# Two-layer trunk of feed-forward blocks and a pooling, attention and state-space mixer

A Trainium2 kernel in Tile, and a series of changes to it. Each change is traced through the code, then its result is given.

The kernel keeps the activations of 288 tokens in SBUF and streams most weights from HBM in slabs of eight 128 by 128 tiles. `Stream` loads each slab into a `raw` tile, rounds it to a `whi` tile on ScalarE, and forms the remainder `wlo` on VectorE or GpSimd, so that `mm3` builds one product from three matmuls in a PSUM bank. The `take` that begins a slab calls `tick`, which keeps loads and splits ahead of use and calls `step`. `step` walks the list `self.work` in order: it lowers an item's delay by one or, at zero, emits the generator's next segment. Delays thus fix the order in which the side work is emitted around the matmuls, while semaphores are generated from tile accesses and slots pass on when the last accessor of a tile is done.

## The inputs

The reference program's inputs, by name, type and shape:

~~~text
x_prompt: float32 [1, 256, 1024]
x_sample: float32 [8, 4, 1024]
mem_prompt: float32 [1, 256, 1024]
state_pool: float32 [2, 8, 15, 512]
state_conv: float32 [2, 8, 3, 2048]
state_ssm: float32 [2, 8, 16, 64, 128]
cache_mem_k: float32 [2, 8, 256, 4, 128]
cache_mem_v: float32 [2, 8, 256, 4, 128]
ffn1_norm: float32 [2, 1024]
ffn1_w_gate: float32 [2, 1024, 2816]
ffn1_w_up: float32 [2, 1024, 2816]
ffn1_w_down: float32 [2, 2816, 1024]
mix_norm: float32 [2, 1024]
w_in: float32 [2, 1024, 7184]
gate_bias: float32 [2, 3072]
pool_w: float32 [2, 4, 128, 128]
pool_scale: float32 [2, 512]
conv_w: float32 [2, 4, 2048]
conv_b: float32 [2, 2048]
dt_bias: float32 [2, 16]
a_log: float32 [2, 16]
d_skip: float32 [2, 16]
ssm_norm: float32 [2, 1024]
mem_norm: float32 [2, 1024]
w_mem_k: float32 [2, 1024, 512]
w_mem_v: float32 [2, 1024, 512]
w_br_pool: float32 [2, 512, 1024]
w_br_ssm: float32 [2, 1024, 1024]
w_br_mem: float32 [2, 512, 1024]
w_o: float32 [2, 1024, 1024]
ffn2_norm: float32 [2, 1024]
ffn2_w_gate: float32 [2, 1024, 2816]
ffn2_w_up: float32 [2, 1024, 2816]
ffn2_w_down: float32 [2, 2816, 1024]
final_norm: float32 [1024]
~~~

## The kernel

This version passes the check below. Parts that the changes do not touch are left out, as marked.

~~~python
from contextlib import ExitStack
import concourse.bass as bass
import concourse.tile as tile
from concourse import mybir
from concourse._compat import with_exitstack
F32 = mybir.dt.float32
F32R = mybir.dt.float32r
AF = mybir.ActivationFunctionType
ALU = mybir.AluOpType
AX = mybir.AxisListType
PSUM = bass.MemoryType.PSUM
L, D, P = 2, 1024, 128
KC = D // P
TP, TS, T = 256, 32, 288
DB, DL = 8, 4
DFF = 2816
FC = DFF // P
NM = 256
EPS = 1e-6
SLAB = 8
N_TILES = L * (2 * 3 * FC * KC + 56 * KC + 2 * 4 * KC + (4 + 8 + 4) * KC + KC * KC)
N_SLABS = N_TILES // SLAB
C_POOL, C_Z, C_XBC, C_DT, C_Q, C_G = 0, 512, 1536, 3584, 3600, 4112
V_F1, V_MIX, V_F2, V_MEM, V_SSM, V_PS, V_GB, V_CW, V_CB, V_DS, V_DT, V_AL = (
    0, 8, 16, 24, 32, 40, 44, 68, 132, 148, 156, 172)
V_N = 188
V_FIN = L * V_N
V_TOT = V_FIN + 8
K_ID, K_M3, K_SL, K_SM, K_SS, K_BM, K_SEL, K_IC = 0, 128, 512, 640, 672, 704, 712, 728
K_PAR, K_PM = K_IC + 64, K_IC + 192
K_TOT = K_PM + 8
H = 16
POOL_W = (2, 4, 8, 16)
UC = 15 + TP + DB * (15 + DL)
CC = 3 + TP + DB * (3 + DL)
def group_order(tiles, cuts):
    for a, b in zip((0,) + cuts[:-1], cuts):
        for t in tiles:
            for k in range(a, b):
                yield t, k
FIRST = (KC - 2, KC)
def ffn_groups(which):
    g, u, d = (f"ffn{which}_w_{x}" for x in ("gate", "up", "down"))
    yield "up", (0, 1), [(g, 0), (u, 0), (g, P), (u, P)], FIRST
    for c in range(2, FC):
        yield "up", (c,), [(g, c * P), (u, c * P)], (KC,)
    cuts = tuple(range(4, FC, 4)) + (FC,)
    for m in range(0, KC, 2):
        yield "down", (m, m + 1), [(d, m * P), (d, m * P + P)], cuts
def mixer_groups():
    def w(kind, c, base, n=KC):
        return kind, (c,), [("w_in", base + c * P)], (n,)
    yield "q", (0, 1, 2, 3), [("w_in", C_Q + c * P) for c in range(4)], FIRST
    for c in list(range(8, 16)) + list(range(8)):
        yield w("xbc", c, C_XBC)
    for c in range(4):
        yield w("u", c, C_POOL)
    for c in range(8):
        yield w("z", c, C_Z)
    for br, name, n in ((0, "w_br_pool", 4), (2, "w_br_mem", 4), (1, "w_br_ssm", KC)):
        for c in range(KC + 2):
            if c < KC:
                yield w(f"g{br}", c, C_G + br * D)
            if c >= 2:
                yield f"b{br}", (c - 2,), [(name, (c - 2) * P)], (n,)
    yield "o", (0, 1, 2, 3), [("w_o", c * P) for c in range(4)], FIRST
    for c in range(4, 8):
        yield "o", (c,), [("w_o", c * P)], (KC,)
def weight_plan():
    plan = []
    for i in range(L):
        for h in range(4):
            plan += [("w_mem_k", i, k * P, h * P) for k in range(KC)]
        for k in range(KC):
            plan += [("w_mem_v", i, k * P, c * P) for c in range(4)]
    for i in range(L):
# ... lines 77 to 81 left out
class Stream:
    def __init__(self, nc, raw_pool, split_pool, wpack):
        self.nc, self.raw_pool, self.split_pool, self.wpack = nc, raw_pool, split_pool, wpack
        self.pos = 0
        self.loaded, self.his, self.split_ = {}, {}, {}
        self.n_loaded = self.n_hi = self.n_lo = 0
        self.work = []
        self.pool_share = 0
    def load_to(self, n):
        while self.n_loaded <= min(n, N_SLABS - 1):
            raw = self.raw_pool.tile([P, SLAB * P], F32, tag="raw", name="raw")
            self.nc.sync.dma_start(out=raw, in_=self.wpack[self.n_loaded])
            self.loaded[self.n_loaded] = raw
            self.n_loaded += 1
    def split_to(self, n_hi, n_lo):
        nc = self.nc
        while self.n_hi <= min(n_hi, N_SLABS - 1):
            hi = self.split_pool.tile([P, SLAB * P], F32R, tag="whi", name="whi", bufs=4)
            nc.scalar.activation(out=hi, in_=self.loaded[self.n_hi], func=AF.Copy)
            self.his[self.n_hi] = hi
            self.n_hi += 1
        while self.n_lo <= min(n_lo, N_SLABS - 1):
            n = self.n_lo
            lo = self.split_pool.tile([P, SLAB * P], F32R, tag="wlo", name="wlo", bufs=3)
            eng = nc.gpsimd if self.pool_share and n % self.pool_share == 0 else nc.vector
            eng.tensor_tensor(out=lo, in0=self.loaded.pop(n), in1=self.his[n].bitcast(F32), op=ALU.subtract)
            self.split_[n] = (self.his.pop(n), lo)
            self.n_lo += 1
    def take(self, n=1):
        s, j = divmod(self.pos, SLAB)
        if j == 0:
            self.split_.pop(s - 1, None)
            self.tick(s)
        assert j + n <= SLAB
        self.pos += n
        hi, lo = self.split_[s]
        return hi[:, j * P:(j + n) * P], lo[:, j * P:(j + n) * P]
    def tick(self, s):
        self.load_to(s + 5)
        self.split_to(s + 1, s + 1)
        self.step()
        self.split_to(s + 3, s + 2)
    def step(self):
        for item in list(self.work):
            if item[0] > 0:
                item[0] -= 1
            elif next(item[1], item) is item:
                self.work.remove(item)
    def start(self, gen, delay=0):
        item = [delay, gen]
        self.work.append(item)
        return item
    def finish(self, items=None):
        for item in list(self.work if items is None else items):
            if item in self.work:
                LATE.append((self.pos, item[1].__name__, item[0]))
                for _ in item[1]:
                    pass
                self.work.remove(item)
LATE = []
@with_exitstack
def trunk_kernel(ctx, tc, wpack, xT, memT, vecs, consts, wdt, wpool, hpool, hconv, h0T, kT, vC,
                 o_y, o_pool, o_conv, o_ssm_p, o_ssm_s, o_mk, o_mv):
    nc = tc.nc
    V, A, G, PE = nc.vector, nc.scalar, nc.gpsimd, nc.tensor
    cp = ctx.enter_context(tc.tile_pool(name="cp", bufs=1))
    rawp = ctx.enter_context(tc.tile_pool(name="rawp", bufs=4))
    splp = ctx.enter_context(tc.tile_pool(name="splp", bufs=3))
    up = ctx.enter_context(tc.tile_pool(name="up", bufs=30))
    k4 = ctx.enter_context(tc.tile_pool(name="k4", bufs=5))
    tp = ctx.enter_context(tc.tile_pool(name="tp", bufs=10))
    t2 = ctx.enter_context(tc.tile_pool(name="t2", bufs=4))
    sp = ctx.enter_context(tc.tile_pool(name="sp", bufs=1))
    rp = ctx.enter_context(tc.tile_pool(name="rp", bufs=2))
    pp_ = ctx.enter_context(tc.tile_pool(name="pp", bufs=7, space=PSUM))
    ctx.enter_context(tc.manual_schedule())
    def unit(name, dt=F32):
        return up.tile([P, 2, T], dt, tag="u", name=name)
    def tmp(name, cols=T, parts=P, dt=F32):
        return tp.tile([P, 384], dt, tag="t", name=name)[:parts, :cols]
    def wide(name, parts=P, cols=512, dt=F32):
        return t2.tile([P, 512], dt, tag="t2", name=name)[:parts, :cols]
    def bank(name):
        return pp_.tile([P, 512], F32, tag="b", name=name)
    def sum_bank(name):
        return pp_.tile([P, 512], F32, tag="a", name=name, bufs=1)
    def blocks(name):
        us = [unit(f"{name}{j}") for j in range(2)]
        for u in us:
            G.memset(u, 0.0)
        return us
    def block_fill(us, srcs, copy):
        for u, src in zip(us, srcs):
            copy(u.rearrange("p a (b s) -> p a b s", b=DB)[:, :, :, 0:DL], src.rearrange("p a (b t) -> p a b t", b=DB))
    def block(us, j, b):
        return chunk(us, j)[:, TS * b:TS * b + TS]
    def tt(out, a, b, op, eng=None):
        (eng or V).tensor_tensor(out=out, in0=a, in1=b, op=op)
    def ts(out, a, s1, op0, s2=None, op1=None):
        if op1 is None:
            V.tensor_scalar(out=out, in0=a, scalar1=s1, scalar2=None, op0=op0)
        else:
            V.tensor_scalar(out=out, in0=a, scalar1=s1, scalar2=s2, op0=op0, op1=op1)
    def stt(out, a, s, b, op0, op1):
        V.scalar_tensor_tensor(out=out, in0=a, scalar=s, in1=b, op0=op0, op1=op1)
    def mm(out, lhsT, rhs, start=True, stop=True):
        PE.matmul(out, lhsT=lhsT, rhs=rhs, start=start, stop=stop)
    def act(out, a, func, **kw):
        A.activation(out=out, in_=a, func=func, **kw)
    W = Stream(nc, rawp, splp, wpack)
    vec = cp.tile([P, V_TOT], F32, name="vec")
    con = cp.tile([P, K_TOT], F32, name="con")
# ... lines 194 to 199 left out
    x = cp.tile([P, KC, T], F32, name="x")
    def col(i, off, c):
        k = i * V_N + off + c
        return vec[:, k:k + 1]
    def hi_of(hi, src, scale=None):
        if scale is None:
            act(hi, src, AF.Copy)
        else:
            act(hi, src, AF.Copy, scale=scale)
    def lo_of(lo, src, hi, scale=None):
        if scale is None:
            tt(lo, src, hi.bitcast(F32), ALU.subtract)
        else:
            stt(lo, src, scale, hi.bitcast(F32), ALU.mult, ALU.subtract)
    def mm3(out, w, xh, xl, first, last):
        mm(out, w[0], xh, first, False)
        mm(out, w[0], xl, False, False)
        mm(out, w[1], xh, False, last)
    def chunk(units, c):
        return units[c // 2][:, c % 2, :]
    def products(tiles, cuts, xs):
        ps = [bank("ps") for _ in tiles]
        for j, k in group_order(range(len(tiles)), cuts):
            mm3(ps[j][:, :T], W.take(), chunk(xs[0], k), chunk(xs[1], k), k == 0, k == cuts[-1] - 1)
        return ps
# ... lines 225 to 231 left out
    def rstd_cols(accs, starts, width, name):
# ... lines 233 to 238 left out
        v = sp.tile([P, 12], F32, tag="rs_v", name="rs_v", bufs=2)[:, :n]
        ts(v, ps[:, :n], 1.0 / width, ALU.mult, EPS, ALU.add)
        r = sp.tile([P, 12], F32, tag="rs_r", name="rs_r", bufs=2)[:, :n]
        act(r, v, AF.Sqrt)
        V.reciprocal(out=r, in_=r)
        t = sp.tile([P, 12], F32, tag="rs_t", name="rs_t", bufs=2)[:, :n]
        tt(t, r, r, ALU.mult)
        tt(t, t, v, ALU.mult)
        ts(t, t, -0.5, ALU.mult, 1.5, ALU.add)
        tt(r, r, t, ALU.mult)
        return r
    TOK = (0, P, T - P)
    def spread(r):
        ps = bank("ps_spread")
        mm(ps[:, 0:P], r[:, 0:1].to_broadcast([P, P]), ident)
        mm(ps[:, P:TP], r[:, 1:2].to_broadcast([P, P]), ident)
        mm(ps[:, TP:T], r[:, 2:3].to_broadcast([P, P]), ident[:, P - TS:P])
        return ps
    class Norm:
        def __init__(self, name, gain):
            self.xh = [unit(f"{name}h{j}", F32R) for j in range(KC // 2)]
            self.xl = [unit(f"{name}l{j}", F32R) for j in range(KC // 2)]
            self.acc = rp.tile([P, T], F32, tag="acc", name="acc", bufs=1)
            self.R = rp.tile([P, T], F32, tag="R", name="R_" + name)
            self.gain = gain
        def add(self, c):
            hi_of(chunk(self.xh, c), x[:, c, :], self.gain(c))
            square(self.acc, x[:, c, :], c == 0)
        def add_lo(self, c):
            lo_of(chunk(self.xl, c), x[:, c, :], chunk(self.xh, c), self.gain(c))
        def finish(self):
            r = rstd_cols([self.acc], TOK, D, "norm")
            yield
            ps = spread(r)
            act(self.R, ps[:, :T], AF.Copy)
            yield
        def xs(self):
            return self.xh, self.xl
    def x_update(cs, pss, norm, scale=None):
        for c, ps in zip(cs, pss):
            if scale is None:
                tt(x[:, c, :], ps[:, :T], x[:, c, :], ALU.add)
            else:
                stt(x[:, c, :], ps[:, :T], scale, x[:, c, :], ALU.mult, ALU.add)
            if norm:
                norm.add(c)
# ... lines 285 to 298 left out
    Rm = cp.tile([P, NM], F32, name="Rm")
    rv = cp.tile([P, 2], F32, name="rv")
    sel2 = cp.tile([48, H], F32R, name="sel2")
# ... lines 302 to 332 left out
    def mem_out(i, kps, h, ksb):
        yield
        tt(ksb[:, h, :], kps[:, :NM], Rm, ALU.mult)
        if h == 3:
            yield
            nc.sync.dma_start(out=o_mk[i], in_=ksb)
    def mem_out_v(i, pss, vsb):
        for m in range(2):
            ts(vsb[:, m, :], pss[m], rv[:, m:m + 1], ALU.mult)
        yield
        nc.sync.dma_start(out=o_mv[i], in_=vsb)
    mem_split(0, range(KC))
    W.split_to(1, 1)
    mn = W.start(mem_norm())
    n0 = Norm("n0", lambda c: col(0, V_F1, c))
    for i in range(L):
        mh, ml = mhl[i]
        ksb = k4.tile([P, 4, NM], F32, tag="k4", name="ksb")
# ... lines 351 to 358 left out
        vsb = k4.tile([P, 2, 512], F32, tag="k4", name="vsb")
# ... lines 360 to 405 left out
    def mixer(i, cur, nxt):
        hc = sp.tile([P, 16, DB, 3], F32, tag="hc", name="hc")
        nc.sync.dma_start(out=hc, in_=hconv[i])
        co = sp.tile([P, 16, 27], F32, tag="co", name="co")
        wd = sp.tile([P, KC, 16], F32, tag="wd", name="wd")
        nc.sync.dma_start(out=wd, in_=wdt[i])
        wdh = sp.tile([P, KC, 16], F32R, tag="wdh", name="wdh")
        wdl = sp.tile([P, KC, 16], F32R, tag="wdl", name="wdl")
        hi_of(wdh, wd)
        lo_of(wdl, wd, wdh)
        wp_ = sp.tile([P, 4, P], F32, tag="wp", name="wp")
        nc.sync.dma_start(out=wp_, in_=wpool[i])
        hp = sp.tile([P, 4, DB, 15], F32, tag="hp", name="hp")
        nc.sync.dma_start(out=hp, in_=hpool[i])
        def seg(ap):
            return ap.rearrange("p (b t) -> p b t", b=DB)
        xh, xl = cur.xs()
        bc = [unit(f"bc{j}") for j in range(4)]
        xsu = [unit(f"xs{j}") for j in range(4)]
        zu, ub, qu = [], [], []
        def conv(c, ps):
            buf, a = tmp("cbuf", CC), tmp("cacc", CC)
# ... lines 428 to 434 left out
            n = CC - 3
            ts(a[:, :n], buf[:, :n], col(i, V_CW, c), ALU.mult)
            for k in range(1, 4):
                stt(a[:, :n], buf[:, k:k + n], col(i, V_CW, 16 * k + c), a[:, :n], ALU.mult, ALU.add)
            yield
            dst = chunk(xsu, c) if c < 8 else chunk(bc, c - 8)
            act(dst[:, :TP], a[:, :TP], AF.Silu, bias=col(i, V_CB, c))
            act(seg(dst[:, TP:T]), seg(a[:, 3 + TP:CC])[:, :, 0:4], AF.Silu, bias=col(i, V_CB, c))
            if c == 7:
                nc.sync.dma_start(out=o_conv[i], in_=co)
        nst = sp.tile([48, TP], F32R, tag="nst", name="nst")
        nac = sp.tile([H, T], F32, tag="nac", name="nac")
        nact = sp.tile([P, 3, H], F32, tag="nact", name="nact")
        dtt = sp.tile([P, 3, H], F32, tag="dtt", name="dtt")
        wt = sp.tile([P, 3, H], F32, tag="wt", name="wt")
        b01 = sp.tile([P, H], F32, tag="b01", name="b01")
        Ms = sp.tile([TS, H, TS], F32, tag="Ms", name="Ms")
        Eb = sp.tile([P, 8, TS], F32, tag="Eb", name="Eb")
        Ee = sp.tile([P, DB, H], F32, tag="Ee", name="Ee")
        cbm = sp.tile([P, 4, 384], F32, tag="cbm", name="cbm")
        Bt = sp.tile([P, 2, 512], F32, tag="Bt", name="Bt")
        Bst = sp.tile([96, 512], F32R, tag="Bst", name="Bst")
        yoff = sp.tile([P, 8, TS], F32, tag="yoff", name="yoff")
        ysm = sp.tile([P, 8, TS], F32, tag="ysm", name="ysm")
        xss, xst, yo, cm = [], [], [], []
        CH = ((0, P), (P, P), (TP, TS))
        def B_(g):
            return chunk(bc, g)
        def C_(g):
            return chunk(bc, 4 + g)
        def dt_work(ps_dt):
            dtr = tmp("dtr", T, H)
            tt(dtr, ps_dt[:H, :T], cur.R[:H], ALU.mult)
            S = [P, 3, H]
            v, e, s, q2, p_, la = (sp.tile(S, F32, tag=f"dt{k}", name=f"dt{k}") for k in range(6))
# ... lines 470 to 473 left out
            for j, (a, n) in enumerate(CH):
                PE.transpose(pt[:n, j * H:(j + 1) * H], dtr[:, a:a + n], ident[:H, :H])
            bias = vec[:, i * V_N + V_DT:i * V_N + V_DT + H]
            tt(v[:, 0:2], pt[:, :2 * H].rearrange("p (a h) -> p a h", a=2),
               bias.unsqueeze(1).to_broadcast([P, 2, H]), ALU.add)
            tt(v[:TS, 2, :], pt[:TS, 2 * H:3 * H], bias[:TS], ALU.add)
            stt(e, v, -1.0, v, ALU.mult, ALU.min)
            act(e, e, AF.Exp)
            ea = sp.tile([P, H], F32, tag="ea", name="ea")
            act(ea, vec[:, i * V_N + V_AL:i * V_N + V_AL + H], AF.Exp)
            yield
            ts(s, e, 2.0, ALU.add)
            V.reciprocal(out=s, in_=s)
            tt(s, s, e, ALU.mult)
            tt(q2, s, s, ALU.mult)
            ts(p_, q2, 1.0 / 15.0, ALU.mult)
            for k in (13, 11, 9, 7, 5, 3):
                stt(p_, p_, 1.0 / k, q2, ALU.add, ALU.mult)
            stt(p_, p_, 1.0, s, ALU.add, ALU.mult)
            ts(v, v, 0.0, ALU.max)
            stt(dtt, p_, 2.0, v, ALU.mult, ALU.add)
            tt(la, dtt, ea.unsqueeze(1).to_broadcast(S), ALU.mult)
            yield
            ph = bank("ps_nac")
            mm(ph[:H, 0:P], la[:, 0, :], tri)
            mm(ph[:H, P:TP], la[:, 1, :], tri)
            mm(ph[:H, TP:T], la[:TS, 2, :], smk)
            pw = bank("ps_suf")
            mm(pw[:, 0:H], slt, la[:, 0, :])
# ... lines 503 to 505 left out
            mm(pw[:, 3 * H:4 * H], ones, la[:, 1, :], False, True)
            act(nst[0:H, :], ph[:H, :TP], AF.Copy)
            V.tensor_copy(out=nac, in_=ph[:H, :T])
            tt(nst[32:32 + H, :], nac[:, :TP], nst[0:H, :].bitcast(F32), ALU.subtract)
            act(wt[:, 0, :], pw[:, 3 * H:4 * H], AF.Exp, scale=-1.0)
            act(wt[:, 1, :], pw[:, H:2 * H], AF.Exp, scale=-1.0)
            act(wt[:TS, 2, :], pw[:TS, 2 * H:3 * H], AF.Exp, scale=-1.0)
            ts(b01, pw[:, 0:H], -1.0, ALU.mult)
            ex = tmp("dex", TS, H)
            act(ex, nac[:, TP:T], AF.Exp, scale=-1.0)
            bd = tmp("dbd", P, H)
            rb = wide("rbd", H)
# ... lines 518 to 530 left out
            mm(pe[:, 256:384], ones[:H, :], bd)
            pr = bank("ps_rb")
            mm(pr[:TS, :], ones[:H, :TS], rb)
            V.tensor_copy(out=nact[:, 0:2].rearrange("p a h -> p (a h)"), in_=pt[:, :2 * H])
            V.tensor_copy(out=nact[:TS, 2], in_=pt[:TS, 2 * H:3 * H])
            yield
            V.tensor_copy(out=Eb.rearrange("p a t -> p (a t)"), in_=pe[:, :256])
            V.tensor_copy(out=Ee.rearrange("p b h -> p (b h)"), in_=pe[:, 256:384])
            tt(Ms, nact[:TS, 2, :].unsqueeze(2).to_broadcast([TS, H, TS]),
               pr[:TS, :].rearrange("p (h t) -> p h t", h=H), ALU.subtract)
            ts(Ms, Ms, 0.0, ALU.min)
            act(Ms, Ms, AF.Exp)
        def cb_work():
            def products_of(gs):
# ... lines 545 to 551 left out
            def masked(todo):
                for g, ps in todo:
                    tt(cbm[:, g, :], ps[:, :384], con[:, K_M3:K_M3 + 384], ALU.mult)
            def turned(j):
                a, n = CH[j]
                pb = bank("ps_bt")
                for g in range(4):
                    PE.transpose(pb[:n, g * P:(g + 1) * P], B_(g)[:, a:a + n], ident)
                return pb
# ... lines 561 to 572 left out
            act(Bst[TS:2 * TS], pb[:TS], AF.Copy)
            tt(Bst[2 * TS:], pb[:TS], Bst[0:TS].bitcast(F32), ALU.subtract)
            cs = tmp("cbs", 4 * TS, TS)
            cs3 = cs.rearrange("p (g t) -> p g t", g=4)
# ... lines 577 to 584 left out
        def xss_work():
            cm.extend(blocks("cm"))
            block_fill(cm, [u[:, :, TP:T] for u in bc[2:]], G.tensor_copy)
            px = [bank("ps_xs0"), bank("ps_xs1")]
            for p in range(8):
                PE.transpose(px[p // 4][:TS, (p % 4) * P:(p % 4 + 1) * P], chunk(xsu, p)[:, TP:T], ident)
            yield
            xw = [wide("xsw", TS) for q in range(2)]
            for q in range(2):
                xss.append(unit(f"xss{q}").rearrange("p a t -> p (a t)")[:TS, :512])
                xst.append(unit(f"xst{q}", F32R).rearrange("p a t -> p (a t)")[:96, :512])
                xs3 = xss[q].rearrange("p (h d) -> p h d", h=8)
                tt(xs3, px[q][:TS, :].rearrange("p (h d) -> p h d", h=8),
                   dtt[:TS, 2, 8 * q:8 * q + 8].unsqueeze(2).to_broadcast([TS, 8, 64]), ALU.mult)
                tt(xw[q].rearrange("p (h d) -> p h d", h=8), xs3,
                   wt[:TS, 2, 8 * q:8 * q + 8].unsqueeze(2).to_broadcast([TS, 8, 64]), ALU.mult, G)
            yield
            for q in range(2):
                act(xst[q][0:TS], xw[q], AF.Copy)
                act(xst[q][2 * TS:], xw[q], AF.Copy)
                tt(xst[q][TS:2 * TS], xw[q], xst[q][0:TS].bitcast(F32), ALU.subtract)
        def sample_state(b):
            hb = k4.tile([P, D], F32, tag="k4", name="hb")
            nc.sync.dma_start(out=hb, in_=h0T[i, b])
            yield
            bm = wide("bm", 96, 512, F32R)
            ts(bm, Bst.bitcast(F32), con[:96, K_BM + b:K_BM + b + 1], ALU.mult)
            yield
            if b == 0:
                yo.append(sum_bank("ps_yo"))
            for g in range(4):
                mm(yo[0][TS * g:TS * g + TS, :256], block(cm, g, b), hb[:, g * 256:(g + 1) * 256], b == 0, b == DB - 1)
            h3 = hb.rearrange("p (h d) -> p h d", h=H)
            tt(h3, h3, Ee[:, b, :].unsqueeze(2).to_broadcast([P, H, 64]), ALU.mult, G)
            pu = [bank("ps_up0"), bank("ps_up1")]
            for g in range(4):
                mm(pu[g // 2][:, (g % 2) * 256:(g % 2 + 1) * 256], bm[:, g * P:(g + 1) * P],
                   xst[g // 2][:, (g % 2) * 256:(g % 2 + 1) * 256])
            yield
            if b == DB - 1:
                ysb = wide("ysb", P, 256)
                act(ysb, yo[0][:, :256], AF.Copy)
            for q in range(2):
                tt(hb[:, q * 512:(q + 1) * 512], hb[:, q * 512:(q + 1) * 512], pu[q], ALU.add)
            yield
            nc.sync.dma_start(out=o_ssm_s[i, b], in_=hb)
            if b == DB - 1:
                pt = bank("ps_yot")
                for j in range(2):
                    PE.transpose(pt[:, j * P:(j + 1) * P], ysb[:, j * P:(j + 1) * P], ident)
                yield
                Y4, E4 = (v.rearrange("p (g j) t -> p j g t", j=2) for v in (yoff, Eb))
                tt(Y4, pt[:, :256].rearrange("p (j g t) -> p j g t", j=2, g=4), E4, ALU.mult)
        def pair(p):
            g = p // 2
            px, prow = bank("ps_x"), bank("ps_row")
            for j in range(2):
                PE.transpose(px[:, j * P:(j + 1) * P], chunk(xsu, p)[:, j * P:(j + 1) * P], ident)
            for j in range(2):
                mm(prow[:, j * TP:(j + 1) * TP], sel2[:, 2 * p + j:2 * p + j + 1].to_broadcast([48, P]), nst)
            yield
            xd, xw = tmp("xd", TP), tmp("xw", TP)
            xd4 = xd.rearrange("p (t h d) -> p t h d", t=2, h=2)
            E = [tmp("E0", 384), tmp("E1", 384)]
            for j in range(2):
                h = 2 * p + j
                for t_ in range(2):
                    ts(E[j][:, TP * t_:TP * t_ + P], prow[:, j * TP + t_ * P:j * TP + (t_ + 1) * P], nact[:, t_, h:h + 1],
                       ALU.subtract, 0.0, ALU.max)
            for j in range(2):
                h = 2 * p + j
                act(E[j][:, P:TP], prow[:, j * TP + P:(j + 1) * TP], AF.Exp, scale=-1.0, bias=b01[:, h:h + 1])
                ed = E[j].rearrange("p (a t) -> p a t", a=3)[:, 0:3:2, :]
                act(ed, ed, AF.Exp, scale=-1.0)
            hs = slice(2 * p, 2 * p + 2)
            tt(xd4, px[:, :TP].rearrange("p (t h d) -> p t h d", t=2, h=2),
               dtt[:, 0:2, hs].unsqueeze(3).to_broadcast([P, 2, 2, 64]), ALU.mult)
            tt(xw.rearrange("p (t h d) -> p t h d", t=2, h=2), xd4,
               wt[:, 0:2, hs].unsqueeze(3).to_broadcast([P, 2, 2, 64]), ALU.mult, G)
            yield
            for j in range(2):
                tt(E[j], E[j], cbm[:, g, :], ALU.mult)
            yield
            py = bank("ps_y")
            def half(k, c, n, src, first, last):
                for j in range(2):
                    mm(py[64 * j:64 * j + 64, c:c + P], xd[:, k * P + 64 * j:k * P + 64 * j + 64],
                       E[j][:, src:src + P], first, last)
            half(0, 0, P, 0, True, True)
            half(0, P, P, P, True, False)
            half(1, P, P, TP, False, True)
            for j in range(2):
                h = 2 * p + j
                mm(py[64 * j:64 * j + 64, TP:T], xss[h // 8][:, (h % 8) * 64:(h % 8 + 1) * 64], Ms[:, h, :])
            mm(py[:, 320:448], xw[:, 0:P], Bt[:, 0, g * P:(g + 1) * P], True, False)
            mm(py[:, 320:448], xw[:, P:TP], Bt[:, 1, g * P:(g + 1) * P], False, True)
            yield
            yc, st = tmp("yc", TP), tmp("st", P)
            xp, zp = chunk(xsu, p), chunk(zu, p)
            stt(yc, xp[:, :TP], col(i, V_DS, p), py[:, :TP], ALU.mult, ALU.add)
            stt(ysm[:, p, :], xp[:, TP:T], col(i, V_DS, p), py[:, TP:T], ALU.mult, ALU.add)
            act(st, py[:, 320:448], AF.Copy)
            tt(zp[:, :TP], zp[:, :TP], yc, ALU.mult)
            yield
            nc.sync.dma_start(out=o_ssm_p[i, p], in_=st)
        ysh, ysl = [], []
        gacc = [None] * 4
        def sample_y():
            tt(ysm, ysm, yoff, ALU.add)
            for g in range(4):
                zs = zu[g][:, :, TP:T]
                tt(zs, zs, ysm[:, 2 * g:2 * g + 2, :], ALU.mult)
                gacc[g] = tmp("gacc")
                for j in range(2):
                    square(gacc[g], zu[g][:, j, :], j == 0)
                if g % 2:
                    yield
        def group_norm():
            r = rstd_cols(gacc, TOK, D // 4, "gn")
            yield
            ps = [spread(r[:, 3 * g:3 * g + 3]) for g in range(2)]
            yield
            for half in range(2):
                nx = []
                for j in range(2):
                    g = 2 * half + j
                    Rg = tmp("Rg")
                    act(Rg, ps[j][:, :T], AF.Copy)
                    tt(zu[g], zu[g], Rg.unsqueeze(1).to_broadcast([P, 2, T]), ALU.mult)
                    if half == 0:
                        nx.append(spread(r[:, 3 * g + 6:3 * g + 9]))
                    ysh.append(unit(f"ysh{g}", F32R))
                    ysl.append(unit(f"ysl{g}", F32R))
                    for c in range(2):
                        hi_of(ysh[g][:, c, :], zu[g][:, c, :], col(i, V_SSM, 2 * g + c))
                yield
                ps = nx
                for g in (2 * half, 2 * half + 1):
                    for c in range(2):
                        lo_of(ysl[g][:, c, :], zu[g][:, c, :], ysh[g][:, c, :], col(i, V_SSM, 2 * g + c))
        yph, ypl = [], []
        po = sp.tile([P, 4, DB + 1, 15], F32, tag="po", name="po")
        def pool_mix(g, ps):
# ... lines 728 to 743 left out
            d = tmp("pd")
            stt(d[:, :TP], at[:, 15:15 + TP], 1.0 / w, u[:, 15:15 + TP], ALU.mult, ALU.subtract)
            stt(seg(d[:, TP:T]), seg(at[:, 15 + TP:UC])[:, :, 15:19], 1.0 / w, us[:, :, 15:19], ALU.mult, ALU.subtract)
            f = tmp("pf", 16)
            tt(f[:, :w - 1], at[:, 15:14 + w], con[:, K_IC + 16 * g:K_IC + 16 * g + w - 1], ALU.mult)
            tt(d[:, :w - 1], f[:, :w - 1], u[:, 15:14 + w], ALU.subtract)
            yield
            pq = bank("ps_pool")
# ... lines 752 to 755 left out
        def softmax(ps, n):
            sc = P ** -0.5
            mx = sp.tile([P, 2], F32, tag="mx", name="mx", bufs=4)
            sm = sp.tile([P, 2], F32, tag="sm", name="sm", bufs=4)
            pr = wide("pr")
            V.tensor_reduce(out=mx[:, :n], in_=ps[:, :n * 256].rearrange("p (a m) -> p a m", a=n), axis=AX.X, op=ALU.max)
            ts(mx[:, :n], mx[:, :n], -sc, ALU.mult)
            for a in range(n):
                act(pr[:, a * 256:(a + 1) * 256], ps[:, a * 256:(a + 1) * 256], AF.Exp, scale=sc, bias=mx[:, a:a + 1],
                    accum_out=sm[:, a:a + 1])
            yield
            V.reciprocal(out=sm[:, :n], in_=sm[:, :n])
            for a in range(n):
                ts(pr[:, a * 256:(a + 1) * 256], pr[:, a * 256:(a + 1) * 256], sm[:, a:a + 1], ALU.mult)
            return pr
        ym, ymh, yml = [], [], []
        qm, pm, sc_, av = [], [], [], []
        def q_blocks():
            qm.extend(blocks("qm"))
            block_fill(qm, [u[:, :, TP:T] for u in qu], G.tensor_copy)
            yield
        def scores(b):
            kb = k4.tile([P, 4, NM], F32, tag="k4", name="kb")
            nc.sync.dma_start(out=kb, in_=kT[i, b])
            yield
            yield
            if b == 0:
                sc_.append(sum_bank("ps_s"))
            for h in range(4):
                mm(sc_[0][TS * h:TS * h + TS, :NM], block(qm, h, b), kb[:, h, :], b == 0, b == DB - 1)
        def sample_weights():
            pr = yield from softmax(sc_[0], 1)
            for m in range(2):
                pm.append(blocks(f"pm{m}"))
            yield
            pt = bank("ps_pt")
            for m in range(2):
                PE.transpose(pt[:, m * P:(m + 1) * P], pr[:, m * P:(m + 1) * P], ident)
            yield
            for m in range(2):
                block_fill(pm[m], [pt[:, m * P + u_ * 64:m * P + u_ * 64 + 64].rearrange("p (a t) -> p a t", a=2)
                                   for u_ in range(2)], lambda o, v: act(o, v, AF.Copy))
        def values(b):
            vb = k4.tile([P, 2, 512], F32, tag="k4", name="vb")
            nc.sync.dma_start(out=vb, in_=vC[i, b])
            yield
            yield
            if b == 0:
                av.append(sum_bank("ps_av"))
            for m in range(2):
                for h in range(4):
                    mm(av[0][TS * h:TS * h + TS, :P], block(pm[m], h, b), vb[:, m, h * P:(h + 1) * P],
                       b == 0 and m == 0, b == DB - 1 and m == 1)
            if b == DB - 1:
                yield
                ys = tmp("ysv", P)
                act(ys, av[0][:, :P], AF.Copy)
                yield
                pt = bank("ps_avt")
                PE.transpose(pt[:, :P], ys, ident)
                yield
                for u_ in range(2):
                    V.tensor_copy(out=ym[u_][:, :, TP:T], in_=pt[:, u_ * 64:u_ * 64 + 64].rearrange("p (a t) -> p a t", a=2))
        kv = []
        def load_prompt_kv():
            kp = k4.tile([P, 4, NM], F32, tag="k4", name="kp")
            nc.sync.dma_start(out=kp, in_=o_mk[i])
            vp = k4.tile([P, 2, 512], F32, tag="k4", name="vp")
            nc.sync.dma_start(out=vp, in_=o_mv[i])
            kv.extend((kp, vp))
            yield
        def prompt_head(h):
            ps = bank("ps_sp")
            for t_ in range(2):
                mm(ps[:, t_ * NM:(t_ + 1) * NM], chunk(qu, h)[:, t_ * P:(t_ + 1) * P], kv[0][:, h, :])
            yield
            pr = yield from softmax(ps, 2)
            yield
            pt = bank("ps_ptp")
            for m in range(2):
                for t_ in range(2):
                    PE.transpose(pt[:, m * 256 + t_ * P:m * 256 + (t_ + 1) * P],
                                 pr[:, t_ * 256 + m * P:t_ * 256 + (m + 1) * P], ident)
            yield
            pp = wide("pp")
            act(pp, pt, AF.Copy)
            yield
            pv = bank("ps_pv")
            for m in range(2):
                mm(pv[:, :TP], kv[1][:, m, h * P:(h + 1) * P], pp[:, m * 256:(m + 1) * 256], m == 0, m == 1)
            yield
            V.tensor_copy(out=chunk(ym, h)[:, :TP], in_=pv[:, :TP])
# ... lines 848 to 855 left out
        def silu_z():
            for g in range(4):
                act(zu[g], zu[g], AF.Silu)
            yield
        def copy_r(dst, ps):
            tt(dst, ps[:, :T], cur.R, ALU.mult)
            yield
        gates, parts = {}, []
        def gate(br, c, ps, dst):
            tt(dst, ps[:, :T], cur.R, ALU.mult)
            act(dst, dst, AF.Sigmoid, bias=col(i, V_GB, br * 8 + c))
            yield
        def merge(br, c, ps):
            g = gates.pop((br, c))
            if br == 0:
                tt(chunk(parts, c), ps[:, :T], g, ALU.mult)
                yield
                return
            m_ = tmp("mg")
            tt(m_, ps[:, :T], g, ALU.mult)
            if br == 2:
                tt(chunk(parts, c), chunk(parts, c), m_, ALU.add, G)
                yield
                return
            tt(m_, chunk(parts, c), m_, ALU.add)
            hi_of(chunk(mgh, c), m_)
            lo_of(chunk(mgl, c), m_, chunk(mgh, c))
            yield
        mgh, mgl = [], []
        norm = None
        items = {}
        for kind, cs, tiles, cuts in mixer_groups():
            c = cs[0]
            if kind == "q":
                items["qm"] = W.start(q_blocks(), 6)
                items["sc"] = [W.start(scores(b), 4 + b) for b in range(DB)]
                items["sw"] = W.start(sample_weights(), 15)
                items["kv"] = W.start(load_prompt_kv(), 25)
                items["va"] = [W.start(values(b), 19 + b) for b in range(DB)]
                items["ph"] = [W.start(prompt_head(h), 28 + 2 * h) for h in range(4)]
                ym.extend(unit(f"ym{j}") for j in range(2))
            if kind == "u" and c == 0:
                W.pool_share = 0
                items["xss"] = W.start(xss_work(), 3)
                items["ss"] = [W.start(sample_state(b), 8 + 2 * b) for b in range(DB)]
                items["pairs"] = [W.start(pair(p), 12 + 7 * p // 4) for p in range(8)]
                items["yo"] = W.start(sample_y(), 29)
                items["gn"] = W.start(group_norm(), 32)
            if kind == "z" and c == 0:
                W.finish(items["conv"])
            if kind == "g2" and c == 0:
                items["ms"] = W.start(mem_split_out(), 0)
            if kind == "b0" and c == 0:
                W.finish(items["pool"])
                parts.extend(unit(f"part{j}") for j in range(4))
            if kind == "b2" and c == 0:
                W.finish([items["ms"]])
            if kind == "b1" and c == 0:
                W.finish([*items["pairs"], items["yo"], items["gn"]])
                mgh.extend(unit(f"mgh{j}", F32R) for j in range(4))
                mgl.extend(unit(f"mgl{j}", F32R) for j in range(4))
            xs = {"b0": (yph, ypl), "b2": (ymh, yml), "b1": (ysh, ysl), "o": (mgh, mgl)}.get(kind, (xh, xl))
            if kind == "o" and c == 0:
                W.step()
            ps = products(tiles, cuts, xs)
            if kind == "xbc":
                items.setdefault("conv", []).extend(W.start(conv(cc, p_), j) for j, (cc, p_) in enumerate(zip(cs, ps)))
                if c == 15:
                    items["cb"] = W.start(cb_work(), 2)
            elif kind == "z":
                if c % 2 == 0:
                    zu.append(unit(f"z{c // 2}"))
                W.start(copy_r(chunk(zu, c), ps[0]))
                if c == 7:
                    W.start(silu_z(), 1)
            elif kind == "u":
                u = unit(f"ub{c}").rearrange("p a t -> p (a t)")[:, :UC]
                ub.append(u)
                G.memset(u[:, 0:15], 0.0)
                G.tensor_copy(out=seg(u[:, 15 + TP:UC])[:, :, 0:15], in_=hp[:, c])
                if c % 2 == 0:
                    yph.append(unit(f"yph{c // 2}", F32R))
                    ypl.append(unit(f"ypl{c // 2}", F32R))
                items.setdefault("pool", []).append(W.start(pool_mix(c, ps[0])))
            elif kind == "q":
                qu.extend(unit(f"q{j}") for j in range(2))
                for c, p_ in zip(cs, ps):
                    W.start(copy_r(chunk(qu, c), p_), c // 2)
                ps_dt = bank("ps_dt")
                for k in range(KC):
                    mm3(ps_dt[:16, :T], (wdh[:, k, :], wdl[:, k, :]), chunk(xh, k), chunk(xl, k), k == 0, k == KC - 1)
                items["dt"] = W.start(dt_work(ps_dt))
                W.pool_share = 2
            elif kind[0] == "g":
                br = int(kind[1])
                gates[br, c] = tmp("gate")
                W.start(gate(br, c, ps[0], gates[br, c]))
            elif kind[0] == "b":
                W.start(merge(int(kind[1]), c, ps[0]))
            else:
                if norm is None:
                    norm = Norm(*nxt)
                W.start(x_update(cs, ps, norm))
        return norm
    cur = n0
    for i in range(L):
        cur = ffn(i, 1, cur, ("n1", lambda c, i=i: col(i, V_MIX, c)))
        cur = mixer(i, cur, ("n2", lambda c, i=i: col(i, V_F2, c)))
        cur = ffn(i, 2, cur, ("n0", lambda c, i=i: col(i + 1, V_F1, c)) if i + 1 < L else None)
    W.finish()
    acc = rp.tile([P, T], F32, tag="acc", name="facc", bufs=1)
# ... lines 967 to 969 left out
    R = rp.tile([P, T], F32, tag="R", name="Rf")
    ps = spread(r)
    act(R, ps[:, :T], AF.Copy)
    for c in range(KC):
        o = tmp("yo")
        stt(o, x[:, c, :], vec[:, V_FIN + c:V_FIN + c + 1], R, ALU.mult, ALU.mult)
        nc.sync.dma_start(out=o_y[:, c, :], in_=o)
_OUTS = [
# ... lines 978 to 985 left out
def _constants():
# ... lines 987 to 994 left out
    c[:96, K_BM:K_BM + DB] = np.tile(np.kron(np.eye(DB), np.ones((DL, 1))), (3, 1))
    c[:H, K_SEL:K_SEL + H] = np.eye(H)
    c[32:32 + H, K_SEL:K_SEL + H] = np.eye(H)
    c[:H, K_PAR:K_PAR + P] = np.tile(np.kron(np.eye(2), np.ones((1, 64))), (8, 1))
# ... lines 999 to 1002 left out
def _layout(inp):
    import numpy as np
    def cat(*a):
        return np.ascontiguousarray(np.concatenate(a, axis=-1))
    def cols(v):
        return v.reshape(-1, P).T
# ... lines 1009 to 1021 left out
    out["wdt"] = np.ascontiguousarray(
        inp["w_in"][:, :, C_DT:C_DT + 16].reshape(L, KC, P, 16).transpose(0, 2, 1, 3))
    out["wpool"] = np.ascontiguousarray(inp["pool_w"].transpose(0, 2, 1, 3))
    out["hpool"] = np.ascontiguousarray(inp["state_pool"].reshape(L, DB, 15, 4, P).transpose(0, 4, 3, 1, 2))
# ... lines 1026 to 1031 left out
def _pack(inp, plan):
    import numpy as np
    buf = np.empty((N_SLABS, P, SLAB * P), np.float32)
    for k, (name, layer, r, c) in enumerate(plan):
        j = (k % SLAB) * P
        buf[k // SLAB, :, j:j + P] = inp[name][layer][r:r + P, c:c + P]
    return buf
# ... lines 1039 to 1056 left out
def kernel(**inputs):
    import numpy as np
    import concourse.bacc as bacc
    from concourse.bass_utils import run_bass_kernel_spmd
    inp = {k: np.asarray(v) for k, v in inputs.items()}
    nc = bacc.Bacc("TRN2", target_bir_lowering=False, num_devices=1)
    arrays = _layout(inp)
    args = [nc.dram_tensor("wpack", (N_SLABS, P, SLAB * P), F32, kind="ExternalInput").ap()]
    for name, a in arrays.items():
        args.append(nc.dram_tensor(name, a.shape, F32, kind="ExternalInput").ap())
    for name, shape in _OUTS:
        args.append(nc.dram_tensor(name, shape, F32, kind="ExternalOutput").ap())
# ... lines 1069 to 1074 left out
~~~

## The check

Each version is built for the chip and then run in the instruction-level simulator with its race detector on. The run must end, and the outputs must be finite and agree with the reference within bounds. A version can fail by a data race (a PSUM bank conflict among them), a semaphore race, a deadlock, NaN or inf, wrong values, a read of memory that it has not written, or a refusal by the build. The simulator fills memory that was never written with NaN and refuses most reads of bytes that still belong to an earlier tile. Tile gives a tile its slot at its first write; tiles of one tag take their slots in the order in which the code first writes them, while other ready work may be reordered; a deadlock over slots is found when the kernel is built.

## Change 1, to the kernel above

This one passes the check and is taken as given; later changes start from it.

~~~diff
--- before.py
+++ after.py
@@ -117,10 +117,9 @@
         hi, lo = self.split_[s]
         return hi[:, j * P:(j + n) * P], lo[:, j * P:(j + n) * P]
     def tick(self, s):
+        self.split_to(s + 3, s + 2)
         self.load_to(s + 5)
-        self.split_to(s + 1, s + 1)
         self.step()
-        self.split_to(s + 3, s + 2)
     def step(self):
         for item in list(self.work):
             if item[0] > 0:
@@ -648,12 +647,11 @@
             E = [tmp("E0", 384), tmp("E1", 384)]
             for j in range(2):
                 h = 2 * p + j
+                pr = prow[:, j * TP:(j + 1) * TP]
                 for t_ in range(2):
-                    ts(E[j][:, TP * t_:TP * t_ + P], prow[:, j * TP + t_ * P:j * TP + (t_ + 1) * P], nact[:, t_, h:h + 1],
-                       ALU.subtract, 0.0, ALU.max)
-            for j in range(2):
-                h = 2 * p + j
-                act(E[j][:, P:TP], prow[:, j * TP + P:(j + 1) * TP], AF.Exp, scale=-1.0, bias=b01[:, h:h + 1])
+                    ts(E[j][:, TP * t_:TP * t_ + P], pr[:, t_ * P:(t_ + 1) * P], nact[:, t_, h:h + 1], ALU.subtract,
+                       0.0, ALU.max)
+                act(E[j][:, P:TP], pr[:, P:TP], AF.Exp, scale=-1.0, bias=b01[:, h:h + 1])
                 ed = E[j].rearrange("p (a t) -> p a t", a=3)[:, 0:3:2, :]
                 act(ed, ed, AF.Exp, scale=-1.0)
             hs = slice(2 * p, 2 * p + 2)
~~~

## Change 2, on top of change 1

~~~diff
--- before.py
+++ after.py
@@ -885,7 +885,7 @@
         for kind, cs, tiles, cuts in mixer_groups():
             c = cs[0]
             if kind == "q":
-                items["qm"] = W.start(q_blocks(), 6)
+                items["qm"] = W.start(q_blocks(), 5)
                 items["sc"] = [W.start(scores(b), 4 + b) for b in range(DB)]
                 items["sw"] = W.start(sample_weights(), 15)
                 items["kv"] = W.start(load_prompt_kv(), 25)
@@ -896,9 +896,9 @@
                 W.pool_share = 0
                 items["xss"] = W.start(xss_work(), 3)
                 items["ss"] = [W.start(sample_state(b), 8 + 2 * b) for b in range(DB)]
-                items["pairs"] = [W.start(pair(p), 12 + 7 * p // 4) for p in range(8)]
-                items["yo"] = W.start(sample_y(), 29)
-                items["gn"] = W.start(group_norm(), 32)
+                items["pairs"] = [W.start(pair(p), 13 + 2 * p) for p in range(8)]
+                items["yo"] = W.start(sample_y(), 32)
+                items["gn"] = W.start(group_norm(), 35)
             if kind == "z" and c == 0:
                 W.finish(items["conv"])
             if kind == "g2" and c == 0:
@@ -938,7 +938,7 @@
             elif kind == "q":
                 qu.extend(unit(f"q{j}") for j in range(2))
                 for c, p_ in zip(cs, ps):
-                    W.start(copy_r(chunk(qu, c), p_), c // 2)
+                    W.start(copy_r(chunk(qu, c), p_), c)
                 ps_dt = bank("ps_dt")
                 for k in range(KC):
                     mm3(ps_dt[:16, :T], (wdh[:, k, :], wdl[:, k, :]), chunk(xh, k), chunk(xl, k), k == 0, k == KC - 1)
~~~

The change starts `q_blocks` one step sooner, spreads the q `copy_r` items over delays 0 to 3, and delays the `pair` items, `sample_y` and `group_norm`. Two things are to be checked: whether every `pair` writes its part of `ysm` before `sample_y` reads it, and whether all four `copy_r` items write `qu` before `q_blocks` reads it.

`step` lowers a nonzero delay by one and otherwise runs one segment, so an item of delay d emits segment n at step d + n. `pair` writes `ysm` in its fifth segment, and pair 7 has delay 13 + 14 = 27, which gives step 32. `sample_y` has delay 32 and reads `ysm` at step 33. Every other pair is earlier, so this place holds.

The q group takes 32 tiles, four slabs, so four steps pass between `W.start(q_blocks(), 5)` and the start of the `copy_r` items. Each xbc group then brings one step. At step 5 the delay of `q_blocks` falls to 0 and `copy_r` 0 writes `chunk(qu, 0)`. At step 6 `q_blocks` stands earlier in `self.work`, so its `G.tensor_copy` of `u[:, :, TP:T]` is emitted first. `copy_r` 1 comes later in that step, 2 and 3 at steps 7 and 8.

The first copy covers both halves of `q0`. Its second half is `chunk(qu, 1)`, still unwritten, so the read meets bytes left by the earlier tile in that `u` slot.

Verdict: it reads memory that it has not written, or goes out of bounds.

Result: the version read memory that it had not written, or went out of bounds.

~~~text
RuntimeError: Attempt to read data for sbuf tensor q0_3164 (id: 453) accessed memory that's potentially conflicting with
  - hidl_822 (line 158, id: 138)
~~~

## Change 3, on top of change 1

~~~diff
--- before.py
+++ after.py
@@ -896,9 +896,9 @@
                 W.pool_share = 0
                 items["xss"] = W.start(xss_work(), 3)
                 items["ss"] = [W.start(sample_state(b), 8 + 2 * b) for b in range(DB)]
-                items["pairs"] = [W.start(pair(p), 12 + 7 * p // 4) for p in range(8)]
-                items["yo"] = W.start(sample_y(), 29)
-                items["gn"] = W.start(group_norm(), 32)
+                items["pairs"] = [W.start(pair(p), 13 + 2 * p) for p in range(8)]
+                items["yo"] = W.start(sample_y(), 32)
+                items["gn"] = W.start(group_norm(), 35)
             if kind == "z" and c == 0:
                 W.finish(items["conv"])
             if kind == "g2" and c == 0:
~~~

The change starts the `pair` items two steps apart from delay 13 and moves `sample_y` and `group_norm` three steps later. Two things are to be checked: whether `sample_y` is emitted after every `pair` and the last `sample_state` have written `ysm` and `yoff`, and whether the `tp` slots suffice for the `pair` temporaries, `gacc` and gates now live together.

An item of delay d emits segment n at step d + n. `pair` writes `ysm` in its fifth segment, so pair p writes at step 18 + 2p, the last at step 32. The last `sample_state` has delay 22 and writes `yoff` in its sixth segment, step 28. `sample_y` reads both at step 33 and fills the last `gacc` at step 34; `group_norm` starts at step 36. Each reader is emitted after its writers.

A pair holds `xd`, `xw`, `E0` and `E1` from segment 2 to segment 4. At most one other pair overlaps it, with `yc` and `st` in segment 5, and `yc` ends there: six tiles, then five. Group `b` c precedes `g` c + 3, whose eight tiles contain a step that runs merge c, so at most three gates are open. Pairs stand before gates and merges in the list, so the peaks are 6 + 3 = 9 and, with `mg`, 5 + 3 + 1 = 9 of ten slots. The last `st` is stored at step 33, ahead of `sample_y`; four `gacc`, three gates and `mg` make eight. The seven PSUM banks of tag `b` suffice as well: at a peak such as step 17 they hold two groups' `ps`, one pair's `px` and `prow`, the `py` of the pair before it and the two `ps_up` banks.

Verdict: it passes the check.

Result: the version passed the check.

## Change 4, on top of change 1

~~~diff
--- before.py
+++ after.py
@@ -117,9 +117,10 @@
         hi, lo = self.split_[s]
         return hi[:, j * P:(j + n) * P], lo[:, j * P:(j + n) * P]
     def tick(self, s):
+        self.load_to(s + 5)
+        self.split_to(s + 1, s + 1)
+        self.step()
         self.split_to(s + 3, s + 2)
-        self.load_to(s + 5)
-        self.step()
     def step(self):
         for item in list(self.work):
             if item[0] > 0:
~~~

The change makes `tick` load first, split to `s + 1`, run `step`, and only then split to `s + 3` and `s + 2`. Two things are to be checked: whether the `raw` slot that `load_to(s + 5)` reuses has had its last reader emitted by then, and whether `split_` holds slab `s` whenever `take` asks for it, from the first slab on.

`raw` has four slots, so slab s + 5 reuses the slot of slab s + 1. The last reader of that tile is the `eng.tensor_tensor` that takes `self.loaded.pop(n)`. The closing `split_to(s + 3, s + 2)` of the tick before runs with limits s + 2 and s + 1, so this subtraction is emitted one tick ahead of the load. At s = 0, slab 5 follows slab 1, which `W.split_to(1, 1)` has already split. The load waits only for work emitted before it.

`take` pops slab s - 1, calls `tick`, and only then reads `self.split_[s]`. Inside the tick, `load_to` has reached s + 5 before anything looks in `self.loaded`, and `split_to(s + 1, s + 1)` fills `split_` through s + 1; at s = 0 slabs 0 and 1 are present. The closing call writes `hi` s + 3 and `lo` s + 2. With four `whi` and three `wlo` slots, both reuse those of slab s - 1. In `products` each `W.take()` is followed by its `mm3` before the next one, so that slab's matmuls precede the tick.

Verdict: it passes the check.

Result: the version passed the check.
